# A change to a kernel

A Trainium2 kernel in Tile. Each change is traced through the code before it is run; then its result is given, and at the end why.

## The inputs

From the reference program:

~~~python
D_MODEL = 2048
BATCH = 1
SEQ = 256
DEPTH = 1
CHUNK = 64
Q_BLOCK = 128
EPS = 1e-6
ROPE_THETA = 10000.0
RET_HEADS = 8
RET_QK_DIM = 128
RET_V_DIM = 256
RET_QK_W = RET_HEADS * RET_QK_DIM
RET_V_W = RET_HEADS * RET_V_DIM
MLA_HEADS = 16
Q_LORA = 512
KV_LORA = 512
QK_NOPE = 128
QK_ROPE = 64
V_HEAD = 128
MLA_QK_DIM = QK_NOPE + QK_ROPE
MLA_V_W = MLA_HEADS * V_HEAD
D_FF = 4 * D_MODEL
IN_SPLITS = (RET_QK_W, RET_QK_W, RET_V_W, RET_V_W, Q_LORA, KV_LORA, QK_ROPE, D_MODEL, D_MODEL)
N_IN = sum(IN_SPLITS)
kernel_name = "hybrid_retention_mla_gated_encoder"
_drawn_inputs = setup_inputs
def setup_inputs(seed: int = 0) -> dict:
    key = jax.random.key(seed)
    ks = jax.random.split(key, 20)
    f32 = jnp.float32
    def nrm(k, shape, fan_in):
        return jax.random.normal(k, shape, f32) * (fan_in ** -0.5)
    def gain(k, shape):
        return 1.0 + 0.02 * jax.random.normal(k, shape, f32)
    x = jax.random.normal(ks[0], (BATCH, SEQ, D_MODEL), f32)
    start = jax.random.randint(ks[1], (BATCH, 1), 0, 4096, dtype=jnp.int32)
    positions = (start + jnp.arange(SEQ, dtype=jnp.int32)[None, :]).astype(jnp.int32)
    return {
        "x": x,
        "positions": positions,
        "norm_mix_g": gain(ks[2], (DEPTH, D_MODEL)),
        "w_in": nrm(ks[3], (DEPTH, D_MODEL, N_IN), D_MODEL),
        "ret_norm_g": gain(ks[4], (DEPTH, RET_V_W)),
        "w_ret_o": nrm(ks[5], (DEPTH, RET_V_W, D_MODEL), RET_V_W),
        "q_a_norm_g": gain(ks[6], (DEPTH, Q_LORA)),
        "w_q_b": nrm(ks[7], (DEPTH, Q_LORA, MLA_HEADS * MLA_QK_DIM), Q_LORA),
        "kv_a_norm_g": gain(ks[8], (DEPTH, KV_LORA)),
        "w_kv_b": nrm(ks[9], (DEPTH, KV_LORA, MLA_HEADS * (QK_NOPE + V_HEAD)), KV_LORA),
        "w_mla_o": nrm(ks[10], (DEPTH, MLA_V_W, D_MODEL), MLA_V_W),
        "w_out": nrm(ks[11], (DEPTH, D_MODEL, D_MODEL), D_MODEL),
        "norm_mlp_g": gain(ks[12], (DEPTH, D_MODEL)),
        "w_up": nrm(ks[13], (DEPTH, D_MODEL, D_FF), D_MODEL),
        "w_down": nrm(ks[14], (DEPTH, D_FF, D_MODEL), D_FF),
        "norm_f_g": gain(ks[15], (D_MODEL,)),
    }
def setup_inputs(seed=0):
    import zlib
    import numpy as np
    out = dict(_drawn_inputs(seed))
    spreads = {}
    factors = {'norm_mix_g': 3.887,
     'ret_norm_g': 22.912,
     'q_a_norm_g': 24.533,
     'kv_a_norm_g': 26.908,
     'norm_mlp_g': 12.366,
     'norm_f_g': 20.905}
    for name, (base, spread) in spreads.items():
        noise = np.random.default_rng([zlib.crc32(name.encode()), seed]).standard_normal(out[name].shape)
        drawn = base * np.exp(spread * noise) if base else spread * noise
        out[name] = __import__('jax').numpy.asarray(drawn.astype(out[name].dtype))
    for name, factor in factors.items():
        out[name] = (out[name] * factor).astype(out[name].dtype)
    return out
~~~

## The kernel

This version passes the check below. Parts that the changes do not touch are left out, as marked.

~~~python
import math
from contextlib import ExitStack
import numpy as np
import concourse.bass as bass
import concourse.bacc as bacc
import concourse.tile as tile
from concourse import mybir
from concourse._compat import with_exitstack
from concourse.bass_utils import run_bass_kernel_spmd
F32 = mybir.dt.float32
F32R = mybir.dt.float32r
BF16 = mybir.dt.bfloat16
# ... lines 13 to 15 left out
P = 128
S = 256
D = 2048
KT = D // P
LORA = 512
LT = LORA // P
RH = 8
MH = 16
CHUNK = 64
DFF = 8192
FT = DFF // P
SU = 3
SJ = KT // 2
ST = SU * 1024 // P
EARLY, LATE = 3, 2
AHEAD = 4
PAIRED = 6
MAKE = 7, 2 * EARLY + 18
SUMS = (4, 7, 10), (0, 1, 2)
MANUAL = {getattr(mybir.EngineType, n) for n in ('Activation', 'DVE', 'PE', 'SP', 'Pool')}
SSF = 68
DP = FT // 2
# ... lines 38 to 44 stand in the diff
EPS = 1e-6
QK_SCALE = float(192.0 ** -0.5)
LOWEST = -3.4e38
WARM = 8
MASKED = -3.0e38
MAGIC = 12582912.0
INV_2PI = float(np.float32(1.0 / (2.0 * math.pi)))
C1 = 6.25
C2 = 17.0 / 512.0
C3 = float(np.float32(2.0 * math.pi - C1 - C2))
PI_F = 3.1415925
V_MIX, V_RET, V_QA, V_KV, V_MLP, V_INV = 0, 16, 32, 36, 40, 56
N_VEC = 60
FIRSTS = 6
LEAD = S + FIRSTS * P
C_ID, C_MASK = 0, 128
# ... lines 61 to 91 left out
def block_kernel(ctx: ExitStack, tc: tile.TileContext, A):
    nc = tc.nc
    V, SC, G, PE = nc.vector, nc.scalar, nc.gpsimd, nc.tensor
    act = ctx.enter_context(tc.tile_pool(name="act", bufs=6))
    wp = ctx.enter_context(tc.tile_pool(name="wp", bufs=3))
    cp = ctx.enter_context(tc.tile_pool(name="cp", bufs=1))
    pmm = ctx.enter_context(tc.tile_pool(name="pmm", bufs=4, space=bass.MemoryType.PSUM))
    pat = ctx.enter_context(tc.tile_pool(name="pat", bufs=4, space=bass.MemoryType.PSUM))
    def big(name, dt=F32, shape=(P, KT, S)):
        return act.tile(list(shape), dt, tag="act16", name=name)
    class Pair:
        def __init__(self, name):
            self.t = [big(f"{name}{i}", F32R, (P, KT // 2, 2, S)) for i in range(2)]
        def both(self, k):
            return self.t[k // 8][:, k % 8].rearrange("p j n -> p (j n)")
        def hi(self, k, sl=slice(None)):
            return self.t[k // 8][:, k % 8, 0, sl]
        def lo(self, k, sl=slice(None)):
# ... lines 110 to 113 left out
    class Lora:
        def __init__(self, t):
            self.t = t
        def both(self, k):
            return self.t[:, k].rearrange("p j n -> p (j n)")
        def hi(self, k, sl=slice(None)):
            return self.t[:, k, 0, sl]
        def lo(self, k, sl=slice(None)):
            return self.t[:, k, 1, sl]
    def mmps(name):
        return pmm.tile([P, 512], F32, tag="mm", name=name)
    def atps(name):
        return pat.tile([P, 512], F32, tag="at", name=name)
    uid = [0]
    def wtile(kind, shape):
        uid[0] += 1
        dt, bufs = (F32, 5) if kind == "raw" else (F32R, 4)
        return wp.tile(shape, dt, tag=kind, bufs=bufs, name=f"{kind}{uid[0]}")
    def weights(src, shape, into=None):
        raw = wtile("raw", shape)
        hi, lo = into or (wtile(kind, shape) for kind in ("hi", "lo"))
        load = nc.sync.dma_start(raw, src)
        if uid[0] < 40:
            tc.keep_in_program_order(load)
        SC.copy(hi, raw)
        V.tensor_tensor(out=lo, in0=raw, in1=hi.bitcast(F32), op=ALU.subtract)
        return hi, lo
    HK = KT // 2
# ... lines 142 to 151 left out
    def t_unit(out, src, x):
        ws = [weights(src[:, half * HK : (half + 1) * HK], [P, HK, P]) for half in range(2)]
        for half, w in enumerate(ws):
            t_pass1(out, w, x, half * HK, HK, half == 0)
        for half, w in enumerate(ws):
            t_pass2(out, w, x, half * HK, HK, half == 1)
    def lora_pair(src, x, spare=False):
        hi, lo = weights(src, [P, 2, LT, P])
# ... lines 160 to 172 left out
    def n_tile(out, w, x, t, k0, nk, start, stop):
        ts = slice(t * P, (t + 1) * P)
        for k in range(nk):
            PE.matmul(out, x.hi(k0 + k, ts), w[0][:, k], start=start and k == 0, stop=False)
            PE.matmul(out, x.lo(k0 + k, ts), w[0][:, k], start=False, stop=False)
        for k in range(nk):
            PE.matmul(out, x.hi(k0 + k, ts), w[1][:, k], start=False, stop=stop and k == nk - 1)
    PRODUCTS = ((3, 0, 0), (4, 0, 1), (2, 1, 0), (5, 1, 1), (6, 2, 0), (1, 2, 1), (7, 3, 0))
    def combine(pair, j, o, pool=None):
# ... lines 182 to 188 left out
            x, q = wtile("raw", [P, n, 2, 2, P]), wtile("raw", [P, n, 4, P])
        hi, lo = pair.span(2 * j, 2 * n)
# ... lines 191 to 196 left out
        V.tensor_tensor(out=a2, in0=a11, in1=a12, op=ALU.subtract)
        V.tensor_tensor(out=a5, in0=a11, in1=a21, op=ALU.subtract)
        yield
        V.tensor_tensor(out=a6, in0=a2, in1=a21, op=ALU.subtract)
        V.tensor_tensor(out=a4, in0=a6, in1=a22, op=ALU.add)
        yield
        split(o[:, :, 0], o[:, :, 1], q)
    class Combos:
        FORM = {2: 0, 5: 1, 6: 2, 4: 3}
        RAW = {1: (1, 0), 3: (0, 1), 7: (1, 1)}
        def __init__(self, name, pair):
            self.name, self.pair, self.t = name, pair, []
# ... lines 209 to 221 left out
    def rings(pool, more, sraw, forms, big=None):
        slot[0] = -1
        env.update(pool=pool, more=more, sraw=sraw, forms=forms, big=big)
    def pair(shape):
        pool, more = env["pool"], env["more"]
        slot[0] += 1
        if slot[0] % (4 + more) < 4:
            return [wtile(kind, shape) for kind in ("hi", "lo")]
        if env["big"]:
            t = env["big"][:, slot[0] % (4 + more) - 4]
            n = math.prod(shape[1:])
            return [t[:, i, :n].rearrange("p (a b) -> p a b", a=shape[1]) for i in range(2)]
        return [
            pool.tile(shape, F32R, tag=f"more{kind}", bufs=more, name=f"more{kind}{uid[0]}_{slot[0]}")
            for kind in ("hi", "lo")
        ]
    class Step:
        def __init__(self, qs, src, x, j, between, end):
            self.qs, self.src, self.x, self.j, self.between, self.end = qs, src, x, j, between, end
            self.ws = {}
        def load(self, part):
            if part:
                return
            self.rb = wtile("raw", [P, 2, 512])
            if env["sraw"]:
                self.ra = env["pool"].tile([P, 2, 512], F32, tag="sraw", bufs=2, name=f"sraw{uid[0]}")
            else:
                self.ra = wtile("raw", [P, 2, 512])
            nc.sync.dma_start(self.ra, self.src[:, :2])
            nc.sync.dma_start(self.rb, self.src[:, 2:])
            forms = env["forms"]
            self.fa, self.fb = (forms[:, (2 * self.j + i) % forms.shape[1]] for i in range(2))
        def prep(self, part):
            if part == 0:
                V.tensor_tensor(
                    out=self.fa, in0=self.rb[:, 1:].to_broadcast([P, 2, 512]), in1=self.ra, op=ALU.add
                )
                self.middle()
            r = (self.ra, self.fa, self.fb, self.rb[:, :1])[part]
            hi, lo = pair([P, r.shape[1], 512])
            split(hi, lo, r)
            self.ws[part] = hi, lo
            if part == 0:
                V.tensor_tensor(out=self.fb[:, 0], in0=self.fa[:, 0], in1=self.ra[:, 1], op=ALU.add)
                V.tensor_tensor(out=self.fb[:, 1], in0=self.fb[:, 0], in1=self.rb[:, 0], op=ALU.add)
        def middle(self):
            pass
        def mm(self, part):
            if part == 0 and self.j == 0:
                self.qs.update({f: (mmps if f in (3, 4, 2, 5) else atps)(f"zs{uid[0]}{f}") for f in (3, 4, 2, 5, 6, 1, 7)})
            if part == 1:
                self.between()
            hi, lo = self.ws.pop(part)
            first, last = self.j == 0, self.j == SJ - 1
            for f, i, o in PRODUCTS:
                if i == part:
                    ah, al = self.x.get(f, self.j)
                    q = self.qs[f]
                    PE.matmul(q, ah, hi[:, o], start=first, stop=False)
                    PE.matmul(q, al, hi[:, o], start=False, stop=False)
                    PE.matmul(q, ah, lo[:, o], start=False, stop=last)
            if part == 3 and last:
# ... lines 284 to 298 stand in the diff
            self.left[f] -= 1
            q, (ah, al), (wh, wl) = self.q[f], a, w
            PE.matmul(q, ah, wh, start=start, stop=False)
            PE.matmul(q, ah, wl, start=False, stop=False)
            PE.matmul(q, al, wh, start=False, stop=self.left[f] == 0)
    class Tokens:
        def __init__(self, pair, j, sets):
            self.pair, self.j, self.sets = pair, j, sets
        def load(self):
            pass
        mix = prep = cut = load
        def block(self, k, t):
            ts = slice(t * P, (t + 1) * P)
            return self.pair.hi(2 * self.j + k, ts), self.pair.lo(2 * self.j + k, ts)
        def get(self, f):
            if f in Combos.RAW:
                return self.block(*Combos.RAW[f])
            c = self.sets[:, self.j]
            return c[:, 0, Combos.FORM[f]], c[:, 1, Combos.FORM[f]]
    class Eight:
        def __init__(self, banks, src, h, into=None):
            self.banks, self.src, self.h, self.into, self.raw, self.ws = banks, src, h, into, {}, {}
        def load(self, part):
            if part == 0:
                self.h.load()
            self.raw[part] = wtile("raw", [P, 2, 512])
            nc.sync.dma_start(self.raw[part], self.src[:, 1:3] if part else self.src[:, 0::3])
        def prep(self, part):
            if part == 0:
                self.h.prep()
            if self.into:
                if part == 0:
                    self.over = big(f"over{uid[0]}", F32R, (P, 2, 2, 2, 512))
                hi, lo = self.over[:, part, 0], self.over[:, part, 1]
            else:
                hi, lo = pair([P, 2, 512])
            split(hi, lo, self.raw.pop(part))
            self.ws[part] = hi, lo
        def add(self, part, t, c):
            hi, lo = self.ws[part]
            i = c if part else 1 - c
            self.banks.add(ROLE[t, c], self.h.block(part, t), (hi[:, i], lo[:, i]))
        def mm(self, part):
            for t in range(2):
                for c in range(2):
                    self.add(part, t, c)
            self.ws.pop(part)
            self.after(part)
        def after(self, part):
            pass
    class Seven(Step):
        def __init__(self, banks, src, h, n, end=None):
            super().__init__(None, src, None, n, None, end)
            self.banks, self.h = banks, h
        def load(self, part):
            if part == 0:
                self.h.load()
            super().load(part)
        def prep(self, part):
            if part == 0:
                self.h.mix()
                self.h.prep()
            super().prep(part)
        def middle(self):
            self.h.cut()
        def mm(self, part):
            hi, lo = self.ws.pop(part)
            for f, i, o in PRODUCTS:
                if i == part:
                    self.banks.add(f, self.h.get(f), (hi[:, o], lo[:, o]))
            if part == 3 and self.end:
                self.end()
    def partial(banks, tmp):
        q = banks.q
        def tt(o, a, b, op):
            V.tensor_tensor(out=o, in0=a, in1=b, op=op)
        t3, e, f, q5 = (tmp[:, i] for i in range(4))
        banks.rest = {(0, 0): q5, (0, 1): e, (1, 0): f, (1, 1): t3}
        SC.copy(t3, q[3])
        tt(e, q[6], t3, ALU.add)
        SC.copy(q5, q[5])
        tt(f, q[2], e, ALU.subtract)
        yield
        tt(e, e, q5, ALU.subtract)
        tt(q5, q5, f, ALU.add)
        yield
    later = []
    def soon(n):
        for entry in list(later):
            entry[0] -= 1
            if entry[0] < 0:
                later.remove(entry)
                entry[1]()
    def stream(parts, after):
        loaded = prepped = 0
        for n, (it, h) in enumerate(parts):
            ahead = AHEAD if n else 2
            while loaded < min(len(parts), n + ahead + 3):
                parts[loaded][0].load(parts[loaded][1])
                loaded += 1
            while prepped < min(len(parts), n + ahead + 1):
                parts[prepped][0].prep(parts[prepped][1])
                prepped += 1
# ... lines 402 to 411 stand in the diff
                later.extend([d if late else 2 * d + 1, lambda: next(sums)] for d in range(2))
            def last(part, banks=banks, half=half):
                if part:
                    for t in range(2):
                        for c in range(2):
                            later.append([2 * t + c, lambda t=t, c=c: done(banks, t, c, 2 * half + c)])
            s = list(range(sets.shape[1]))[: len(at[half])]
            n = [j for j in order if j not in s]
            for m in range(KP):
                if m in at[half]:
                    j = s.pop(0)
                    st = Seven(banks, src[half, j], Tokens(x, j, sets), count, end if m == max(at[half]) else None)
                    parts += [(st, h) for h in range(4)]
                    count += 1
                else:
# ... lines 427 to 432 stand in the diff
        t3, e, f, q5 = (tmp[:, i] for i in range(4))
        c11, c12, c21, c22 = (out[:, t, c] for t in range(2) for c in range(2))
        def tt(eng, o, a, b, op=ALU.add):
            eng.tensor_tensor(out=o, in0=a, in1=b, op=op)
        SC.copy(t3, qs[3])
        tt(V, e, qs[6], t3)
        SC.copy(q5, qs[5])
        tt(V, f, qs[2], e, ALU.subtract)
        SC.copy(c12, qs[1])
        tt(V, c21, qs[4], f)
        SC.copy(c22, qs[7])
        tt(V, c11, q5, f)
        yield
        tt(V, e, e, q5, ALU.subtract)
        yield
        tt(V, c12, c12, e)
        yield
        tt(V, c22, c22, t3)
        yield
    def join(out, ps):
        t = rope_pool.tile([P, S], F32, tag="join", bufs=2, name="join")
        SC.copy(t, ps[:, S:])
        V.tensor_tensor(out=out, in0=ps[:, :S], in1=t, op=ALU.add)
    def joined(ps):
        t = rope_pool.tile([P, S], F32, tag="val", bufs=2, name="val")
        join(t, ps)
        return t
    def split(hi, lo, val, scale=None):
        if scale is None:
            SC.copy(hi, val)
            V.tensor_tensor(out=lo, in0=val, in1=hi.bitcast(F32), op=ALU.subtract)
        else:
            SC.activation(hi, val, AF.Copy, scale=scale)
            V.scalar_tensor_tensor(
                lo, in0=val, scalar=scale, in1=hi.bitcast(F32), op0=ALU.mult, op1=ALU.subtract
            )
# ... lines 469 to 477 left out
    rope_pool = rctx.enter_context(tc.tile_pool(name="rope", bufs=2))
# ... lines 479 to 481 left out
    for _ in range(WARM):
        PE.matmul(spin, cold[:, :P], cold, start=True, stop=True)
    xctx = ExitStack()
    xcp = xctx.enter_context(tc.tile_pool(name="xcp", bufs=1))
    xc = xcp.tile([P, 3, 2, 4, P], F32R, name="xc")
# ... lines 487 to 490 left out
        PE.matmul(out, sh, mh, start=start, stop=False)
        PE.matmul(out, sh, ml, start=False, stop=False)
        PE.matmul(out, sl, mh, start=False, stop=stop)
# ... lines 494 to 500 left out
    ident = con[:, C_ID : C_ID + P]
# ... lines 502 to 506 left out
        t = lead0[:, N_VEC:] if k == 0 else wtile("raw", [P, LEAD])
        d = N_VEC + k * LEAD
        cuts = {0: (-N_VEC, S, S + 3 * P, LEAD), 1: (0, S + 3 * P, LEAD)}.get(k, (0, LEAD))
        for c0, c1 in zip(cuts, cuts[1:]):
# ... lines 511 to 515 left out
        elif k in (7, 11):
# ... lines 517 to 520 left out
        hi, lo = (wtile(kind, [P, FIRSTS * P]) for kind in ("hi", "lo"))
# ... lines 522 to 529 left out
    vec = cp.tile([P, N_VEC], F32, name="vec")
# ... lines 531 to 537 left out
        for _ in range(2):
# ... lines 539 to 543 left out
        V.scalar_tensor_tensor(kk, in0=ang, scalar=-1.0, in1=ang, op0=ALU.mult, op1=ALU.max)
# ... lines 545 to 548 left out
    def rms(out, ss, n, width):
        V.tensor_scalar(out, ss, 1.0 / n, EPS, op0=ALU.mult, op1=ALU.add)
        G.tensor_tensor(out=out, in0=out, in1=negh[:, :width], op=ALU.pow)
# ... lines 552 to 554 left out
    rx = cp.tile([P, 2], F32, name="rx")
# ... lines 556 to 562 left out
    rxb = rope_pool.tile([P, S], F32, tag="rxb", bufs=1, name="rxb")
    V.tensor_copy(rxb, pb[:, :S])
    tabs = []
    def table(j):
# ... lines 567 to 572 left out
        tc.keep_in_program_order(SC.activation(sin, ang, AF.Sin, scale=sgn))
        tc.keep_in_program_order(SC.activation(cos, kk, AF.Sin, scale=-1.0, bias=halfpi))
# ... lines 575 to 577 left out
        tabs.append((cos, sin))
    table(0)
    table(1)
    def rope(out, ps, cos, sin, step):
        n = ps.shape[1]
        tmp = rope_pool.tile([P, n, S], F32, tag="rope", bufs=1, name="rope")
        cos, sin = (t.rearrange("p (o n) -> p o n", o=1) for t in (cos, sin))
        for d in range(0, P, step):
            s = d + step if (d // step) % 2 == 0 else d - step
            V.tensor_tensor(
                out=tmp[d : d + step],
                in0=ps[s : s + step],
                in1=sin[s : s + step].to_broadcast([step, n, S]),
                op=ALU.mult,
            )
        V.tensor_tensor(out=out, in0=ps, in1=cos.to_broadcast([P, n, S]), op=ALU.mult)
        V.tensor_tensor(out=out, in0=out, in1=tmp, op=ALU.add)
    qk = big("qk", shape=(P, 2, RH, S))
    class Turned:
        def __init__(self, u):
            self.u, self.raw, self.ws = u, {}, {}
        def load(self, part):
            self.raw[part] = wtile("raw", [P, HK, P])
            nc.sync.dma_start(self.raw[part], A["w_rqk"][self.u][:, part * HK : (part + 1) * HK])
        def prep(self, part):
            hi, lo = pair([P, HK, P])
            split(hi, lo, self.raw.pop(part))
            self.ws[part] = hi, lo
        def mm(self, part):
            if part == 0:
                self.ps = atps(f"qk{self.u}")
            w = self.ws.pop(part)
            t_pass1(self.ps, w, x, part * HK, HK, part == 0)
            t_pass2(self.ps, w, x, part * HK, HK, part == 1)
            if part:
                h, i = divmod(self.u, 2)
                if i == 0:
                    vals[h] = rope_pool.tile([P, 2, S], F32, tag="val", bufs=2, name=f"val{h}")
                join(vals[h][:, i], self.ps)
                if i:
                    later.append([1, lambda: rope(qk[:, :, h], vals.pop(h), *tabs[0], 64)])
    vals = {}
# ... lines 620 to 626 stand in the diff
    def run(parts, after=lambda n: None):
        with tc.manual_schedule(engines=MANUAL):
            stream(parts, after)
            while later:
                soon(0)
    def room(name, more, sraw, big=None):
        ctx = ExitStack()
        pool = ctx.enter_context(tc.tile_pool(name=name, bufs=1))
        tmp = pool.tile([P, 4, 512], F32, name=f"{name}sums")
        rings(pool, more, sraw, pool.tile([P, 2, 2, 512], F32, name=f"{name}forms"), big)
        return ctx, pool, tmp
    spare = big("sparea", F32R, (P, 2, 2, 1024))
    sums = big("sumsa", shape=(P, 8, 512))
    tmp = sums[:, :4]
    rings(None, 2, False, sums[:, 4:].rearrange("p (a b) n -> p a b n", a=2), spare)
    parts = [(t, h) for t in map(Turned, range(FIRSTS, 2 * RH)) for h in range(2)]
    making = iter([])
    def after(n):
        nonlocal making
        if n in XC:
            i = 2 * XC.index(n)
            making = combine(x, i, xc[:, i : min(i + 2, 3)], ip)
        next(making, None)
        if n in EARLIES:
            h = EARLIES.index(n)
            rope(qk[:, :, h], early[:, 2 * h : 2 * h + 2], *tabs[0], 64)
    run(product(parts, "rv", A["w_rv"], x, xc, tmp, SEVEN["rv"], tokens(rv, AF.Copy), range(KP)), after)
    ictx.close()
    ry = Pair("ry")
    def n_cols(name, src, x, c, between=()):
        pss = [mmps(f"{name}{c}{t}") for t in range(2)]
        todo = iter(between)
        for kq in range(4):
            n_unit(pss, src[4 * c + kq], x, 4 * kq, 4, kq == 0, kq == 3)
            fn = next(todo, None)
# ... lines 662 to 664 left out
    with tc.tile_pool(name="rp", bufs=1) as rp:
        dec = rp.tile([P, RH, 256], F32, name="dec")
        nc.sync.dma_start(dec, A["dec"])
        preps, sgs, sds, ons = {}, {}, {}, {}
        def ret_gates():
            for g in range(RH // 2):
                pss = [mmps(f"rg{g}{t}") for t in range(2)]
                for kq in range(4):
                    for kh in range(2):
                        src = A["w_rg"][4 * g + kq][:, 2 * kh : 2 * kh + 2]
# ... lines 675 to 690 left out
        def ret_scores(h):
            q, k = qk[:, 0, h], qk[:, 1, h]
            qs, ks, _ = preps[h]
# ... lines 694 to 702 left out
        def ret_values(h):
# ... lines 704 to 718 left out
            V.tensor_scalar(rs, mv[:, :, 1], EPS, None, op0=ALU.add)
            G.tensor_tensor(out=rs, in0=rs, in1=negh, op=ALU.pow)
            for t in range(2):
                V.tensor_scalar(
# ... lines 723 to 727 left out
                    op1=ALU.mult,
                )
            ons[h] = on
        def ret_out(h):
            on = ons.pop(h)
            sg = sgs[h // 2][:, :, h % 2 * S : h % 2 * S + S]
            V.tensor_tensor(out=on, in0=on, in1=sg, op=ALU.mult)
            pT = atps(f"rt{h}")
            for j in range(2):
                for t in range(2):
                    o = j * S + t * P
                    PE.transpose(pT[:, o : o + P], on[:, t, j * P : (j + 1) * P], ident)
            for j in range(2):
                e = 2 * h + j
                split(ry.hi(e), ry.lo(e), pT[:, j * S : (j + 1) * S], scale=vec[:, V_RET + e : V_RET + e + 1])
        ret_prep(0)
        gates = ret_gates()
        for h in range(RH):
            next(gates)
            next(gates)
            ret_scores(h)
            if h + 1 < RH:
                ret_prep(h + 1)
            if h > 1:
                ret_out(h - 2)
            next(gates)
            next(gates)
            ret_values(h)
        spare = big("spare", F32R, (P, 2, 2, 1024))
        m1 = big("m1", shape=(P, 2, D))
        ret_out(RH - 2)
# ... lines 759 to 769 stand in the diff
        if n == 20:
            making = combine(ry, 0, yc[:, :2], kp)
        elif n == 32 and yc.shape[1] > 2:
# ... lines 773 to 859 stand in the diff
        heads, probs, outs = {}, {}, {}
        vkp = big("vkp", F32R, (P, 8, 512))
        kcross = vkp[:, 4].rearrange("p (j n) -> p j n", j=2)
        kround = vkp[:, 7].rearrange("p (j n) -> p j n", j=2)
        kfull = mp.tile([P, 2, P], F32, name="kfull")
        G.memset(kfull, 0.0)
        sides = [slice(64 * j, 64 * j + 64) for j in range(2)]
        for j, b in enumerate(sides):
            V.tensor_copy(kfull[b, j], kpe[b, :P])
            SC.copy(kround[b, j], kpe[b])
            SC.copy(kcross[b, 1 - j], kpe[b])
        for j, b in enumerate(sides):
            other = sides[1 - j]
            for t in range(2):
                SC.copy(kround[other, j, t * P : (t + 1) * P], kfull[other, j])
            V.tensor_tensor(out=kcross[b, j], in0=kpe[b], in1=kround[b, j].bitcast(F32), op=ALU.subtract)
        def mla_scores(h):
# ... lines 877 to 879 left out
            pS = atps(f"ms{h}")
            PE.matmul(pS[:, :P], q0, k0, start=True, stop=False)
            PE.matmul(pS[:, :P], pe0[:, :P], kfull[:, j], start=False, stop=True)
            mm3(pS[:, P:384], (qs[:, 0], qs[:, 1]), (ks[:, 0], ks[:, 1]), stop=False)
            PE.matmul(pS[:, P:384], ps[:, j], kcross[:, j], start=False, stop=False)
            PE.matmul(pS[:, P:384], ps[:, j], kround[:, j], start=False, stop=True)
            pr = mp.tile([P, 384], F32, tag="pr", bufs=3, name=f"pr{h}")
            mx = mp.tile([P, 32], F32, tag="mx", bufs=4, name=f"mx{h}")[:, :4]
            parts = (slice(0, P), slice(P, 384))
            for j, sl in enumerate(parts):
                V.tensor_tensor_reduce(
                    pr[:, sl], pS[:, sl], mask[:, sl], QK_SCALE, LOWEST, ALU.add, ALU.max, mx[:, j : j + 1]
                )
            V.tensor_scalar(mx[:, :2], mx[:, :2], -1.0, None, op0=ALU.mult)
            for j, sl in enumerate(parts):
                SC.activation(
                    pr[:, sl], pr[:, sl], AF.Exp, bias=mx[:, j : j + 1],
                    accum_out=mx[:, 2 + j : 3 + j],
                )
            V.reciprocal(mx[:, 2:], mx[:, 2:])
            for j, sl in enumerate(parts):
                SC.activation(pr[:, sl], pr[:, sl], AF.Copy, scale=mx[:, 2 + j : 3 + j])
            probs[h] = pr
        def mla_turn(h):
            pr = probs[h]
            pT = atps(f"mt{h}")
# ... lines 906 to 925 left out
        cq, ckv = Lora(cc[:, :LT]), Lora(cc[:, LT:])
        mg = Pair("mg")
        mo = {}
        def mla_projections(g):
            j0 = 2 * (g % 2)
            raw = rope_pool.tile([P, 2, S], F32, tag="val", bufs=2, name=f"raw{g}")
# ... lines 932 to 976 left out
        def mo_part(c, kp):
            src = A["w_mla_o"][4 * c + kp // 2][:, kp % 2 * 2 : kp % 2 * 2 + 2]
# ... lines 979 to 1014 left out
        def merge_turn(c):
            for jj in range(2):
                pT = atps(f"mt{c}{jj}")
# ... lines 1018 to 1036 left out
    def mlp_turn(c):
        for jj in range(2):
            pT = atps(f"ht{c}{jj}")
# ... lines 1040 to 1075 left out
    def square(pair, ps):
        t = zp.tile([P, 2, S], F32, tag="hs", bufs=5, name=f"hs{pair}")
        SC.activation(t, ps.rearrange("p (j n) -> p j n", j=2), AF.Relu)
        store(pair, 0, t)
    class Unit:
        def __init__(self, i, order, between=None):
            self.i, self.order, self.between, self.raw, self.ws = i, order, between, {}, {}
        def load(self, part):
            self.raw[part] = wtile("raw", [P, HK, P])
            nc.sync.dma_start(self.raw[part], A["w_up"][self.i][:, part * HK : (part + 1) * HK])
        def prep(self, part):
            hi, lo = pair([P, HK, P])
            split(hi, lo, self.raw.pop(part))
            self.ws[part] = hi, lo
        def mm(self, part):
            if part == 0:
                self.ps = atps(f"z{self.i}")
            w = self.ws.pop(part)
            t_pass1(self.ps, w, hT, part * HK, HK, part == 0)
            t_pass2(self.ps, w, hT, part * HK, HK, part == 1)
            if part:
                self.evict()
            if self.between:
                self.between(part)
        def evict(self):
            pair, n = divmod(ST + self.i, 2)
# ... lines 1102 to 1104 left out
            def rest():
# ... lines 1106 to 1109 left out
    def turn(u, jj):
        pT = atps(f"zt{u}{jj}")
        for j in range(2):
            kt = 2 * jj + j
            for t in range(2):
                o = j * S + t * P
                src = zo[:, 0, 2 * t + kt // 4, kt % 4 * P : kt % 4 * P + P]
                PE.transpose(pT[:, o : o + P], src, ident)
        square(4 * u + jj, pT)
# ... lines 1119 to 1134 left out
    parts = [(e, h) for h in range(2) for e in early]
# ... lines 1136 to 1138 left out
    room = len(units) - len(whole)
# ... lines 1140 to 1157 left out
    hp = ctx.enter_context(tc.tile_pool(name="hp", bufs=1))
    combs, sets = {}, {}
    ssf = cp.tile([P, 2, SSF], F32, name="ssf")
    rf = cp.tile([P, 2], F32, name="rf")
    class Hidden:
        def __init__(self, j):
            self.j = j
        def load(self):
            self.raw = hp.tile([P, 2, S], F32, tag="hl", bufs=4, name=f"hl{uid[0]}")
            nc.sync.dma_start(self.raw, hid[self.j])
        def prep(self):
            self.t = hp.tile([P, 2, 2, S], F32R, tag="dd", bufs=4, name=f"dd{uid[0]}")
            split(self.t[:, 0], self.t[:, 1], self.raw)
# ... lines 1171 to 1184 left out
        def cut(self):
            if self.q is not None:
                split(sets[self.j][:, 0], sets[self.j][:, 1], self.q)
# ... lines 1188 to 1196 left out
    class Kept(Eight):
        def mm(self, part):
            pass
# ... lines 1200 to 1204 left out
        V.scalar_tensor_tensor(h, in0=p, scalar=rh2[:, t : t + 1], in1=h, op0=ALU.mult, op1=ALU.add)
    def finish(half, t, c, n, lo=0, hi=512):
        h = residual(half, t, c)[:, lo:hi]
        ps = both[half].q[ROLE[t, c]][:, lo:hi]
        V.scalar_tensor_tensor(h, in0=ps, scalar=rh2[:, t : t + 1], in1=h, op0=ALU.mult, op1=ALU.add)
        def square():
            SC.activation(ps, h, AF.Square, accum_out=ssf[:, t, n : n + 1])
        return square
    def scale(t, c):
        h = residual(0, t, c)
        V.tensor_tensor(out=h, in0=h, in1=gt[:, 0, c * 512 : (c + 1) * 512], op=ALU.mult)
# ... lines 1216 to 1226 left out
        V.scalar_tensor_tensor(r, in0=ssf[:, t, n : n + 1], scalar=1.0 / D, in1=r, op0=ALU.mult, op1=ALU.add)
# ... lines 1228 to 1237 left out
    both = [Banks("dn", half, DP, len(at)) for half, at in enumerate(DS)]
    order = [*range(ST // 2, DP), *range(ST // 2)]
    orders = order, placed(order, DS[0], DS[1])
    hooks, kept, count = {}, [], 0
    for half, banks in enumerate(both):
        at = DS[half]
        def end(banks=banks):
# ... lines 1245 to 1264 left out
    def after(n):
# ... lines 1266 to 1271 left out
        elif n in MAKE:
# ... lines 1273 to 1289 left out
    with tc.manual_schedule(engines=MANUAL):
        stream(parts, after)
        assert not later
        for t in range(2):
            for c in range(2):
# ... lines 1295 to 1304 left out
                else:
                    halves = [finish(1, t, 1, 3, 0, 256)]
                    halves.append(finish(1, t, 1, 4, 256, 512))
                    for square in halves:
                        square()
                    sums(t, 3)
                    sums(t, 4)
        for lo, hi in ((1024, 1280), (0, 256), (1280, 2048), (256, 1024)):
            normalize(1, lo, hi)
def _t_units(w):
    k, n = w.shape
    return np.ascontiguousarray(w.reshape(k // P, P, n // P, P).transpose(2, 1, 0, 3))
def _n_units(w):
    k, n = w.shape
    u = w.reshape(k // 512, 4, P, n // 512, 512).transpose(3, 0, 2, 1, 4)
    return np.ascontiguousarray(u.reshape(-1, P, 4, 512))
def _s_steps(w):
    k, n = w.shape
    b = w.reshape(k // 256, 2, P, n // 1024, 2, 512)
    q = np.stack([b[:, 0, :, :, 1], b[:, 1, :, :, 0], b[:, 1, :, :, 1], b[:, 0, :, :, 0]], axis=3)
    return np.ascontiguousarray(q.transpose(2, 0, 1, 3, 4))
def _cols(v):
    return np.asarray(v).reshape(-1, P).T
def kernel(x, positions, norm_mix_g, w_in, ret_norm_g, w_ret_o, q_a_norm_g, w_q_b,
           kv_a_norm_g, w_kv_b, w_mla_o, w_out, norm_mlp_g, w_up, w_down, norm_f_g):
    x2 = np.ascontiguousarray(np.asarray(x).reshape(S, D))
    w_in = np.asarray(w_in)[0]
    offs = np.cumsum([1024, 1024, 2048, 2048, 512, 512, 64, 2048])
    s_rq, s_rk, s_rv, s_rg, s_cq, s_ckv, s_kpe, s_gret, s_gmla = np.split(w_in, offs, axis=1)
    qb = np.asarray(w_q_b)[0].reshape(LORA, MH, 192)
    kvb = np.asarray(w_kv_b)[0].reshape(LORA, MH, 256)
    def four(w):
        u = _t_units(np.ascontiguousarray(w).reshape(LORA, -1))
        return np.ascontiguousarray(u.reshape(-1, 4, P, LT, P).transpose(0, 2, 1, 3, 4))
    rqk = np.stack([_t_units(s_rq), _t_units(s_rk)], axis=1).reshape(16, P, KT, P)
    xt = x2.reshape(S, KT, P).transpose(2, 1, 0)
    lead = np.concatenate([xt, *rqk[:FIRSTS]], axis=2)
    vecs = [_cols(v) for v in (norm_mix_g, ret_norm_g, q_a_norm_g, kv_a_norm_g, norm_mlp_g)] + [_rope_cols()]
    ins = {
        "x": x2,
        "lead": np.ascontiguousarray(np.concatenate(vecs + [lead.reshape(P, -1)], axis=1)),
        "positions": np.ascontiguousarray(np.asarray(positions).reshape(S)),
        "con": _consts(),
        "dec": _decay(),
        "w_rqk": rqk,
        "w_rv": _s_steps(s_rv),
# ... lines 1351 to 1360 stand in the diff
        "w_kn": four(kvb[:, :, :128]),
        "w_v": _n_units(np.ascontiguousarray(kvb[:, :, 128:]).reshape(LORA, D)),
        "w_mla_o": _n_units(np.asarray(w_mla_o)[0]),
        "w_out": _n_units(np.asarray(w_out)[0]),
        "w_up_s": _s_steps(np.asarray(w_up)[0][:, : SU * 1024]),
        "w_up": _t_units(np.asarray(w_up)[0][:, SU * 1024 :]),
        "w_down": _s_steps(np.asarray(w_down)[0]),
        "norm_f_g": np.ascontiguousarray(np.asarray(norm_f_g).reshape(D)),
    }
    nc = bacc.Bacc("TRN2", target_bir_lowering=False, num_devices=1, dynamic_dma_scratch_size=2048)
    A = {
        n: nc.dram_tensor(n, a.shape, mybir.dt.from_np(a.dtype), kind="ExternalInput").ap()
        for n, a in ins.items()
    }
    A["out"] = nc.dram_tensor("out", (S, D), F32, kind="ExternalOutput").ap()
    with tile.TileContext(nc, schedule_with_timeline_sim=True) as tc:
        block_kernel(tc, A)
    res = run_bass_kernel_spmd(nc, [ins], core_ids=[0])
    return np.asarray(res.results[0]["out"]).reshape(1, S, D)
~~~

## The check

Each version is built for the chip and then run in the instruction-level simulator with its race detector on. The run must end, and the outputs must be finite and agree with the reference within bounds. A version can fail by a data race, a semaphore race, a deadlock, NaN or inf, wrong values, a read of memory that it has not written, or a refusal by the build. The simulator fills memory that was never written with NaN and refuses most reads of bytes that still belong to an earlier tile. Tile gives a tile its slot at its first write; tiles of one tag take their slots in the order in which the code first writes them, while other ready work may be reordered; a deadlock over slots is found when the kernel is built.

## Change 1, to the kernel above

~~~diff
--- before.py
+++ after.py
@@ -38,7 +38,7 @@
 KP = KT // 2
 XC = 2, 10
 EARLIES = 7, 15, 60
-SEVEN = {"rv": ((2, 4, 5), (2, 4, 5)), "gr": ((3, 5), (2, 4, 5)), "yr": ((2, 4, 5), (2, 4, 5)), "gm": ((3, 5, 6), (2, 4, 5))}
+SEVEN = {"rv": ((2, 4, 5), (2, 4, 5)), "gr": ((3, 5), (2, 4, 5)), "yr": ((2, 4, 5), (2, 4, 5)), "c": ((3, 5, 6),), "gm": ((4, 5, 6), (2, 4, 5))}
 DS = (4, 7, 9, 12, 14, 17, 19, 22, 24, 27), (3, 5, 7, 9, 11, 13, 15, 17, 19, 21, 24, 27)
 KEPT = 3
 MORE = 3
@@ -284,15 +284,16 @@
                 self.end()
     ROLE = {(0, 0): 0, (0, 1): 1, (1, 0): 4, (1, 1): 7}
     class Banks:
-        def __init__(self, name, half, pairs, steps):
+        def __init__(self, name, half, pairs, steps, parity=None):
             self.name, self.half, self.q = name, half, {}
+            self.parity = half if parity is None else parity
             self.left = {f: steps for f in range(1, 8)}
             self.left[0] = 0
             for f in ROLE.values():
                 self.left[f] += 2 * (pairs - steps)
         def add(self, f, a, w):
             if f not in self.q:
-                self.q[f] = (mmps if (f in ROLE.values()) == (self.half == 0) else atps)(f"{self.name}{self.half}{f}")
+                self.q[f] = (mmps if (f in ROLE.values()) == (self.parity == 0) else atps)(f"{self.name}{self.half}{f}")
                 start = True
             else:
                 start = False
@@ -402,10 +403,10 @@
             it.mm(h)
             after(n)
             soon(n)
-    def product(parts, name, src, x, sets, tmp, at, done, order):
+    def product(parts, name, src, x, sets, tmp, at, done, order, flip=0, extra=None):
         count = sum(isinstance(p, Seven) for p, h in parts if h == 0)
-        for half in range(2):
-            banks = Banks(name, half, KP, len(at[half]))
+        for half in range(len(at)):
+            banks = Banks(name, half, KP, len(at[half]), (half + flip) % 2)
             def end(banks=banks, half=half):
                 sums = partial(banks, tmp)
                 late = max(at[half]) > KP - 3
@@ -427,6 +428,8 @@
                     j = n.pop(0)
                     st = Eight(banks, src[half, j], Tokens(x, j, sets))
                     parts += [(st, h) for h in range(2)]
+                if extra and m == 1:
+                    parts.append((extra, 0))
             st.after = last
         return parts
     def s_end(qs, out, tmp):
@@ -620,7 +623,7 @@
     rv = big("rv", shape=(P, 2, D))
     def tokens(out, act):
         def done(banks, t, c, col):
-            o = out[:, t, col * 512 : (col + 1) * 512]
+            o = (out() if callable(out) else out)[:, t, col * 512 : (col + 1) * 512]
             V.tensor_tensor(out=o, in0=banks.q[ROLE[t, c]], in1=banks.rest[t, c], op=ALU.add)
             later.append([1, lambda: SC.activation(o, o, act, scale=rx[:, t : t + 1])])
         return done
@@ -759,11 +762,77 @@
         ret_out(RH - 1)
     kctx, kp, tmp = room("kb", 2, False, spare)
     yc = kp.tile([P, max(map(len, SEVEN["yr"])), 2, 4, P], F32R, name="yc")
+    kpe = rope_pool.tile([P, S], F32, tag="kpe", bufs=1, name="kpe")
+    craw = kp.tile([P, 2, 2, LORA], F32, name="craw")
+    ssc = kp.tile([P, 2, 2], F32, name="ssc")
+    rc = kp.tile([P, 2, 2], F32, name="rc")
+    lazy = {}
+    def late(name, *args, **kw):
+        if name not in lazy:
+            lazy[name] = big(name, *args, **kw)
+        return lazy[name]
     def gated(banks, t, c, col):
         o, p = m1[:, t, col * 512 : (col + 1) * 512], banks.rest[t, c]
         V.tensor_tensor(out=p, in0=banks.q[ROLE[t, c]], in1=p, op=ALU.add)
         V.tensor_tensor(out=o, in0=o, in1=p, op=ALU.mult)
+    def compressed(banks, t, c, col):
+        o, p = craw[:, t, c], banks.rest[t, c]
+        V.tensor_tensor(out=o, in0=banks.q[ROLE[t, c]], in1=p, op=ALU.add)
+        def square():
+            SC.activation(p, o, AF.Square, scale=rx[:, t : t + 1], accum_out=ssc[:, c, t : t + 1])
+        later.append([1, square])
+    class Key:
+        def load(self, part):
+            self.raw = wtile("raw", [P, KT, 64])
+            nc.sync.dma_start(self.raw, A["w_kpe"])
+        def prep(self, part):
+            self.ws = [t.rearrange("p k (j n) -> p k j n", j=2) for t in pair([P, HK, P])]
+            for i, t in enumerate(self.ws):
+                split(t[:, :, 0], t[:, :, 1], self.raw[:, i * HK : (i + 1) * HK])
+        def mm(self, part):
+            ps = atps("kpe")
+            for k in range(KT):
+                w = self.ws[k // HK][:, k % HK].rearrange("p j n -> p (j n)")
+                PE.matmul(ps, w, x.both(k), start=k == 0, stop=k == KT - 1)
+            a, b = (rope_pool.tile([P, S], F32, tag="join", bufs=2, name=f"key{i}") for i in range(2))
+            lo, hi = slice(0, 64), slice(64, P)
+            SC.copy(a[lo], ps[lo, S:])
+            SC.copy(b[lo], ps[hi, :S])
+            V.tensor_tensor(out=a[lo], in0=ps[lo, :S], in1=a[lo], op=ALU.add)
+            V.tensor_tensor(out=a[lo], in0=a[lo], in1=b[lo], op=ALU.add)
+            V.tensor_tensor(out=a[lo], in0=a[lo], in1=rxb[lo], op=ALU.mult)
+            SC.copy(a[hi], a[lo])
+            def turn():
+                rope(*(t.rearrange("p (o n) -> p o n", o=1) for t in (kpe, a)), *tabs[1], 32)
+            later.append([2, turn])
+    def norm(c):
+        rms(rc[:, c], ssc[:, c], LORA, 2)
+        V.tensor_tensor(out=rc[:, c], in0=rc[:, c], in1=rx, op=ALU.mult)
+        for t in range(2):
+            V.tensor_scalar(craw[:, t, c], craw[:, t, c], rc[:, c, t : t + 1], None, op0=ALU.mult)
+    def turned(c):
+        cc = late("cc", F32R, shape=(P, 2 * LT, 2, S))
+        s = 1 - c
+        pTs = [mmps(f"lt{s}{jj}") for jj in range(2)]
+        for jj, pT in enumerate(pTs):
+            for j in range(2):
+                for t in range(2):
+                    o = j * S + t * P
+                    k = 2 * jj + j
+                    PE.transpose(pT[:, o : o + P], craw[:, t, c, k * P : (k + 1) * P], ident)
+        def cut():
+            for jj, pT in enumerate(pTs):
+                for j in range(2):
+                    k = 2 * jj + j
+                    g = (V_QA, V_KV)[s] + k
+                    o = cc[:, LT * s + k]
+                    split(o[:, 0], o[:, 1], pT[:, j * S : (j + 1) * S], scale=vec[:, g : g + 1])
+        later.append([1, cut])
     parts = product([], "gr", A["w_gret"], x, xc, tmp, SEVEN["gr"], tokens(m1, AF.Sigmoid), range(KP))
+    product(parts, "yr", A["w_ret_o"], ry, yc, tmp, SEVEN["yr"], gated, range(KP))
+    product(parts, "c", A["w_c"], x, xc, tmp, SEVEN["c"], compressed, range(KP), 0, Key())
+    begin = len(parts)
+    product(parts, "gm", A["w_gmla"], x, xc, tmp, SEVEN["gm"], tokens(lambda: late("gm", shape=(P, 2, D)), AF.Sigmoid), range(KP), 1)
     making = iter([])
     def after(n):
         nonlocal making
@@ -773,87 +842,14 @@
             making = combine(ry, 2, yc[:, 2:], kp)
         if n % 2 == 0:
             next(making, None)
-    run(product(parts, "yr", A["w_ret_o"], ry, yc, tmp, SEVEN["yr"], gated, range(KP)), after)
+        if n - begin in (3, 4):
+            norm(n - begin - 3)
+        if n - begin in (5, 6):
+            turned(n - begin - 5)
+    run(parts, after)
     kctx.close()
+    cc, gm = lazy["cc"], lazy["gm"]
     with ExitStack() as mctx:
-        cc = big("cc", F32R, shape=(P, 2 * LT, 2, S))
-        kpe = rope_pool.tile([P, S], F32, tag="kpe", bufs=1, name="kpe")
-        lp = ExitStack()
-        lpool = lp.enter_context(tc.tile_pool(name="lp", bufs=1))
-        def lora_norm(s, parts):
-            n = len(parts) // 2
-            cn = lpool.tile([P, 2, LORA], F32, name=f"cn{s}")
-            ss = lpool.tile([P, 2, 32], F32, name=f"ss{s}")[:, :, :n]
-            for i, (t, c0, ps) in enumerate(parts):
-                o = cn[:, t, c0 : c0 + ps.shape[1]]
-                SC.activation(
-                    o, ps, AF.Square, scale=rx[:, t : t + 1], accum_out=ss[:, t, i // 2 : i // 2 + 1]
-                )
-            r = lpool.tile([P, 64], F32, name=f"rc{s}")[:, :2]
-            if n == 1:
-                rms(r, ss[:, :, 0], LORA, 2)
-            else:
-                V.tensor_tensor(out=r, in0=ss[:, :, 0], in1=ss[:, :, 1], op=ALU.add)
-                rms(r, r, LORA, 2)
-            V.tensor_tensor(out=r, in0=r, in1=rx, op=ALU.mult)
-            for t, c0, ps in parts:
-                V.tensor_scalar(cn[:, t, c0 : c0 + ps.shape[1]], ps, r[:, t : t + 1], None, op0=ALU.mult)
-            return cn
-        def lora_turn(s, cn):
-            pTs = [atps(f"lt{s}{jj}") for jj in range(2)]
-            for jj, pT in enumerate(pTs):
-                for j in range(2):
-                    for t in range(2):
-                        o = j * S + t * P
-                        k = 2 * jj + j
-                        PE.transpose(pT[:, o : o + P], cn[:, t, k * P : (k + 1) * P], ident)
-            yield
-            for jj, pT in enumerate(pTs):
-                for j in range(2):
-                    k = 2 * jj + j
-                    g = (V_QA, V_KV)[s] + k
-                    o = cc[:, LT * s + k]
-                    split(o[:, 0], o[:, 1], pT[:, j * S : (j + 1) * S], scale=vec[:, g : g + 1])
-            yield
-        pkv = [[mmps(f"kv{t}"), mmps(f"kw{t}")] for t in range(2)]
-        for k in range(0, KT, 2):
-            for half in range(2):
-                w = weights(A["w_ckv"][k // 2, half], [P, 2, 288])
-                for t in range(2):
-                    n_tile(pkv[t][half][:, :288], w, x, t, k, 2, k == 0, k == KT - 2)
-        kn = lpool.tile([P, 2, 2, 64], F32, name="kn")
-        for t in range(2):
-            for j in range(2):
-                SC.activation(kn[:, t, j], pkv[t][1][:, 224:288], AF.Copy, scale=rx[:, t : t + 1])
-        cn = lora_norm(1, [(t, 288 * j, pkv[t][j][:, : 288 - 64 * j]) for j in range(2) for t in range(2)])
-        def late_turn():
-            for _ in lora_turn(1, cn):
-                pass
-            pk = atps("pk")
-            for t in range(2):
-                PE.transpose(pk[:, t * P : (t + 1) * P], kn[:, t].rearrange("p j n -> p (j n)"), ident)
-            rope(
-                kpe.rearrange("p (o n) -> p o n", o=1), pk[:, :S].rearrange("p (o n) -> p o n", o=1), *tabs[1], 32
-            )
-        pcq = [atps(f"cq{t}") for t in range(2)]
-        for k in range(0, KT, 2):
-            w = weights(A["w_cq"][k // 2], [P, 2, 512])
-            for t in range(2):
-                n_tile(pcq[t], w, x, t, k, 2, k == 0, k == KT - 2)
-            if k == 2:
-                late_turn()
-        gm = big("gm", shape=(P, 2, D))
-        kctx, kp, tmp = room("kc", 2, False)
-        turning = None
-        def after(n):
-            nonlocal turning
-            if n == 0:
-                turning = lora_turn(0, lora_norm(0, [(t, 0, pcq[t]) for t in range(2)]))
-            elif n in (2, 3):
-                next(turning)
-        run(product([], "gm", A["w_gmla"], x, xc, tmp, SEVEN["gm"], tokens(gm, AF.Sigmoid), range(KP)), after)
-        kctx.close()
-        lp.close()
         xctx.close()
         mp = mctx.enter_context(tc.tile_pool(name="mp", bufs=1))
         my = Pair("my")
@@ -1351,10 +1347,8 @@
         "w_rg": _n_units(s_rg),
         "w_gret": _s_steps(s_gret),
         "w_ret_o": _s_steps(np.asarray(w_ret_o)[0]),
-        "w_cq": np.ascontiguousarray(s_cq.reshape(8, 2, P, 512).transpose(0, 2, 1, 3)),
-        "w_ckv": np.ascontiguousarray(
-            np.concatenate([s_ckv, s_kpe], axis=1).reshape(8, 2, P, 2, 288).transpose(0, 3, 2, 1, 4)
-        ),
+        "w_c": _s_steps(np.concatenate([s_ckv, s_cq], axis=1)),
+        "w_kpe": np.ascontiguousarray(s_kpe.reshape(KT, P, 64).transpose(1, 0, 2)),
         "w_gmla": _s_steps(s_gmla),
         "w_qpe": four(qb[:, :, 128:]),
         "w_qn": four(qb[:, :, :128]),
~~~

### Trace

1. The diff, in order.
 - `SEVEN`: adds `"c": ((3, 5, 6),)`; `gm` half 0 becomes (4, 5, 6).
 - `Banks`: a `parity` picks which of the tags "mm" and "at" holds the ROLE banks.
 - `product`: takes `flip` and `extra`, and loops over `len(at)`.
 - `tokens`: `out` may be a callable.
 - New tiles `craw`, `ssc`, `rc` in `kp`; `kpe` in `rope_pool`; `cc` and `gm` are lazy in "act16".
 - New `compressed`, `Key`, `norm`, `turned`; `yr`, `c` and `gm` are appended to one `parts`.
 - `after`: calls `norm` at `n - begin in (3, 4)` and `turned` at (5, 6).
 - The old LoRA block with its pools `lp` and `kc` goes.
 - Inputs: `w_c` and `w_kpe` replace `w_cq` and `w_ckv`.

2. Weights. `_s_steps` of a [2048, 1024] array gives (1, 8, 128, 4, 512), so `src[half, j]` with half 0 and j 0 to 7 is in range. Column block 0 is s_ckv and block 1 is s_cq. `turned(c)` uses `s = 1 - c`: block 0 goes to `cc[:, 4..7]` with V_KV, block 1 to `cc[:, 0..3]` with V_QA. That matches `Lora(cc[:, :LT]), Lora(cc[:, LT:])`. `w_kpe` is [128, 16, 64], equal to the raw tile. Consistent.

3. `Key.mm`. The stationary operand is 64 high columns then 64 low columns; the moving operand is x high then x low. `ps[lo, :S]` is wh·xh, `ps[lo, S:]` is wh·xl, `ps[hi, :S]` is wl·xh. The three are summed into `a[lo]`, each add with one PSUM input at most, then scaled by `rxb` and copied to `a[hi]`. Output is 512 fp32, one bank. All 128 partitions of `a` are written before `rope` reads them.

4. "at" slots around `Key`. Could `atps("kpe")` find no slot? `yr` half 1 has parity 1, so its ROLE banks fill the four "at" slots, read by `gated` calls after its last part. `c` has parity 0 with its first Seven at m = 3; m = 0 and 1 are Eights that add only to ROLE banks in "mm". `Key` comes after the parts of m = 1, index 4 of `c`. The four `gated` calls run at `soon` of the last `yr` part and of the next three indices (0, 1, 2 of `c`). All have been issued before index 4. The key bank is read within the same `mm`, before the Sevens write "at". No cycle there.

5. "act16" has 6 slots. During the run x holds 2, ry 2, spare 1, m1 1. `cc` is first written by `cut` and `gm` by its first `done`, both after the last `yr` matmul reads ry. Two slots are free by then.

6. "mm" slots at `turned`. `c`'s ROLE banks 0, 1, 4, 7 are in "mm"; `turned(0)` takes two tiles and `turned(1)` two. `gm` has flip 1, so half 0 puts non-role banks in "mm", first at the Seven of m = 4, index 8 after `begin`. `cut` for `turned(1)` is queued in `after(begin+6)` with count 1: 0 at `soon(begin+6)`, run at `soon(begin+7)`. Its tiles are read before index 8. This explains (4, 5, 6).

7. Who writes `ssc` before `norm`? The writer is `accum_out=ssc[:, c, t : t + 1]` in `square`. `stream` runs `it.mm(h)`, `after(n)`, `soon(n)` in that order. `soon` does `entry[0] -= 1` and runs an entry when `entry[0] < 0`, over the snapshot `list(later)`. The last part of `c` is index begin−1, an Eight at m = 7, whose `last` queues `[2 * t + c, ...]`.
 - (t 0, c 0), count 0: `compressed` at `soon(begin-1)`.
 - (0, 1), count 1: at `soon(begin)`.
 - (1, 0), count 2: 1, 0, −1 at `soon(begin+1)`.
 - (1, 1), count 3: at `soon(begin+2)`.

8. Each `compressed` appends `[1, square]`. It is not in that call's snapshot, so the next `soon` makes it 0 and the one after runs it. Squares therefore run as follows.
 - (0, 0) at `soon(begin+1)`.
 - (0, 1) at `soon(begin+2)`.
 - (1, 0) at `soon(begin+3)`.
 - (1, 1) at `soon(begin+4)`.

9. `norm(0)` is called by `after(begin+3)`, which precedes `soon(begin+3)`. It executes `rms(rc[:, c], ssc[:, c], LORA, 2)`, whose first line is `V.tensor_scalar(out, ss, 1.0 / n, EPS, ...)` over both columns of `ssc[:, 0]`. Column t = 1 is written by square (1, 0), which is issued only afterwards. `norm(1)` at `after(begin+4)` likewise precedes square (1, 1). Could the tail loop or another line issue the square earlier? `while later: soon(0)` runs only after `stream`, and nothing else drains `later`.

10. Does dependency tracking turn the order round? Tile orders accesses by the code's program order: here the read comes first and the later ACTIVATE becomes a write after a read. `manual_schedule` over all engines offers no line that reverses it. No `memset` or other line writes `ssc`. So the column holds no value of this tile on any schedule. The page on the ScalarE activation tables says of the accumulator output that it adds the results along the free dimension; it supplies no earlier value.

11. Other consequences. `norm` also scales `craw[:, 1, 0]` in place, and square (1, 0) then reads the scaled data. That comes after the first bad read. `craw` itself is complete: (1, 0) is added at `soon(begin+1)`.

12. Space. `kp` gains `craw` (8 KiB) and tiny tiles while `kc` and `lp` disappear. The full sum cannot be formed from printed lines; nothing printed shows an overflow.

13. Weighing. Banks, slots, layouts and key arithmetic close. The certain fault is the read of the second column of `ssc[:, 0]` in `norm(0)`, one `soon` before its writer. If the read were let through, never-written bytes would carry NaN into `rc`; the read itself is met first. The forecast is a refused read of memory not yet written, with NaN as the runner-up.

Verdict before the run: it reads memory that it has not written, or goes out of bounds (chance of passing: 4 in 100).

### Result

The version read memory that it had not written, or went out of bounds.

~~~text
RuntimeError: Attempt to read data for sbuf tensor ssc_2735 (id: 447) accessed memory that's potentially conflicting with
  - on7_2691 (line 715, id: 435)
~~~

## Trying a fix

Steps 7 to 9 found it: `ssc_2735` (id 447) is read by `norm(0)` before its t = 1 column is written, and those bytes still belong to `on7_2691` (id 435, line 715). Both norms must come after their own squares, so each moves one part later.

~~~diff
--- before.py
+++ after.py
@@ -843,6 +843,6 @@
         if n % 2 == 0:
             next(making, None)
-        if n - begin in (3, 4):
-            norm(n - begin - 3)
+        if n - begin in (4, 5):
+            norm(n - begin - 4)
         if n - begin in (5, 6):
             turned(n - begin - 5)
~~~

`norm(0)` at `after(begin+4)` follows square (1, 0) at `soon(begin+3)`; `norm(1)` at `after(begin+5)` follows square (1, 1) at `soon(begin+4)`. `turned` stays at 5 and 6, still one part after its norm, so `cut` ends by `soon(begin+7)`, before `gm` needs the "mm" slots at index 8. No tile is added. The remaining risk is wrong values or a race in the rest of `c`, `Key` or `gm`, which the first fault may have hidden. Chance of passing: 85 in 100.

The patched version passed the check.

The run confirms the order cure, and no race or wrong value showed behind it; the patched version was not run on a chip. The patch cures the fault and adds no more order than needed. It gives up slack: where the forecast says `turned` is "still one part after its norm", the gap was two parts and is now one. The "mm" timing of `cut` is unchanged.

## Why change 1 failed

The rule is the code's own: in `stream`, `after(n)` precedes `soon(n)`, so of the work queued in `later` a hook sees only what the `soon` calls of earlier trips have issued. On a chip the only writer of the column would be issued after its reader, and the scale would come from stale bytes. The `2 * t + c` counts stand in the passing kernel too, where no printed hook reads what they issue; `lora_norm` there issued its squares before `rms`.

The trace in hindsight. The forecast was right, and steps 7 to 9 decided it. Step 13 is false where it says "never-written bytes would carry NaN into `rc`": the message shows the bytes belonged to `on7`, so stale data of that tile would be carried. Steps 9 and 11 named two more faults, the early read in `norm(1)` and the scaling of `craw[:, 1, 0]` before its square; the patched version has neither, since each norm now follows its own squares. Its pass is consistent with the slot and bank conclusions of steps 4 to 6 in the simulator. Step 12 left the space sum open because of left-out lines; the build of the patched version showed no overflow.

To carry over. When a consumer is pinned to a part index while its producers sit in nested countdown queues, count every producer down to the trip it is issued on, including the last one, and compare it with whether the consumer's hook runs before or after the queue on that trip.
